# A change to a kernel

A Trainium2 kernel in raw Bass. Each change is traced through the code before it is run; then its result is given, and at the end why.

## The inputs

From the reference program:

~~~python
D_MODEL = 1024
BATCH = 1
SEQ = 512
DEPTH = 1
PLE_DIM = 256
ROPE_THETA = 500000.0
EPS = 1e-6
NEG_INF = -1e30
MIX_WIDTH = D_MODEL
MLA_V_DIM = 64
MLA_NOPE_DIM = 64
MLA_ROPE_DIM = 32
MLA_QK_DIM = MLA_NOPE_DIM + MLA_ROPE_DIM
MLA_WIDTH = MIX_WIDTH // 2
MLA_HEADS = MLA_WIDTH // MLA_V_DIM
MLA_Q_RANK = 3 * D_MODEL // 8
MLA_KV_RANK = 4 * MLA_V_DIM
Q_BLOCK = 128
DIL_HEAD_DIM = 64
DIL_WIDTH = MIX_WIDTH - MLA_WIDTH
DIL_HEADS = DIL_WIDTH // DIL_HEAD_DIM
DIL_ROT_DIM = DIL_HEAD_DIM // 4
DIL_PATTERNS = ((128, 1), (512, 4), (2048, 16))
IN_SPLITS = (MLA_Q_RANK, MLA_KV_RANK, MLA_ROPE_DIM, DIL_WIDTH, DIL_WIDTH, DIL_WIDTH)
IN_WIDTH = sum(IN_SPLITS)
PEER_KEYS = 128
PEER_EXPERTS = PEER_KEYS * PEER_KEYS
PEER_HEADS = 8
PEER_QDIM = 128
PEER_HALF = PEER_QDIM // 2
PEER_TOPK = 16
PEER_CHUNK = 128
_first_inputs = first_inputs
_narrow_inputs = first_inputs
DEPTH_2 = 2
ATT_HEADS = 8
ATT_KV_HEADS = 2
HEAD_DIM = 64
Q_RANK = 256
IDX_HEADS = 8
IDX_DIM = 64
def setup_inputs(seed=0):
    out = dict(first_inputs(seed))
    for name, value in second_inputs(seed + 1).items():
        if name != "x":
            out[name + "_2"] = value
    return out
def setup_inputs(seed=0):
    import zlib
    import numpy as np
    out = dict(_drawn_inputs(seed))
    spreads = {}
    factors = {'g_ple': 8.0,
     'g_mix_2': 8.0,
     'w_in_2': 3.166,
     'g_cq_2': 8.0,
     'w_q_up_2': 8.0,
     'w_iq_up_2': 8.0,
     'g_qn_2': 8.0,
     'g_kn_2': 8.0,
     'g_ik_2': 8.0,
     'conv_w_2': 8.0,
     'conv_b_2': 200.0,
     'i_bias_2': 200.0,
     'f_bias_2': 8.0,
     'g_mh_2': 8.0,
     'w_out_2': 3.197,
     'g_mlp_2': 8.0,
     'g_ple_2': 75.148,
     'w_ple_gate_2': 6.713,
     'b_ple_gate_2': 200.0}
    for name, (base, spread) in spreads.items():
        noise = np.random.default_rng([zlib.crc32(name.encode()), seed]).standard_normal(out[name].shape)
        drawn = base * np.exp(spread * noise) if base else spread * noise
        out[name] = __import__('jax').numpy.asarray(drawn.astype(out[name].dtype))
    for name, factor in factors.items():
        out[name] = (out[name] * factor).astype(out[name].dtype)
    return out
~~~

## The kernel

This version passes the check below. Parts that the changes do not touch are left out, as marked.

~~~python
from contextlib import ExitStack
import numpy as np
import concourse.bass as bass
from concourse import mybir
F32 = mybir.dt.float32
F32R = mybir.dt.float32r
I32 = mybir.dt.int32
U32 = mybir.dt.uint32
ALU = mybir.AluOpType
ACT = mybir.ActivationFunctionType
AX = mybir.AxisListType
P128 = 128
T = 512
NT = T // P128
D = 1024
ND = D // P128
EPS = 1e-6
NEG = -1e30
TAKEN = -3e38
PLE = 256
AREA, AREA_SMALL = 25300, 8800
QR, KVR, RR = 384, 256, 32
MH, NOPE, VD = 8, 64, 64
QK = NOPE + RR
IN1 = QR + KVR + RR + 3 * 512
NE, KEYS, PH, TOPK = 16384, 128, 8, 16
ETG = 8
IN2 = 2640
NSEL = 128
IDX_SCALE = (8 ** -0.5) * (64 ** -0.5)
DFF = 4096
GC = {}
def _cols(layout):
    at = 0
    for name, n in layout:
        GC[name] = at
        at += n
    GC["g_out2"] = GC["g_out"] + 4 if "g_out" in GC else 0
    return at
N_GAIN = _cols([("g_mix", 8), ("g_cq", 3), ("g_ckv", 2), ("g_out", 8), ("g_ffn", 8), ("g_ple", 8)]
# ... lines 41 to 43 left out
RC = {"g_final": 0}
# ... lines 45 to 49 left out
N_ROW = 1024 + 2 * 208
CC = {"ident": 0, "iota": 128, "before": 256, "upto": 768, "causal": 896, "head": 1408, "iota16": 1920,
      "cos_m": 1936, "sin_m": 2000, "cos_d": 2064, "sin_d": 2096, "inv": 2128}
N_CONST = 2136
# ... lines 54 to 65 left out
    pos = np.arange(T, dtype=np.float32)
    def tables(rot):
        inv = np.float32(500000.0) ** (-np.arange(0, rot, 2, dtype=np.float32) / np.float32(rot))
        ang = (pos[:, None] * inv[None, :]).astype(np.float64)
        return inv, [f(ang).astype(np.float32).reshape(NT, P128, -1).transpose(1, 0, 2).reshape(P128, -1)
                     for f in (np.cos, np.sin)]
# ... lines 72 to 78 left out
    bias = np.where(n > 0, np.log(np.maximum(n, 1)) * 8.0, NEG).astype(np.float32)
    return c, bias
def weight_plan(A):
    plan = []
    def add(name, W, c0, n, rows=None):
        r0, r1 = rows or (0, W.shape[0])
        for k in range(r0, r1, 512):
            m = min(512, r1 - k)
            plan.append((name, W[k:k + m, c0:c0 + n], m // P128, n))
# ... lines 88 to 93 left out
    for name in ("w_out", "w_peer_q"):
        for c in range(2):
            add(name, A[name], 512 * c, 512)
    def up(g):
        for u in range(ETG // 4):
            add("peer_uT", A["peer_uT"], (g * ETG + 4 * u) * 128, 512)
    ngroups = KEYS // ETG
    up(0)
    for g in range(ngroups):
        if g + 1 < ngroups:
            up(g + 1)
        for c in range(2):
            add("peer_v", A["peer_v"], 512 * c, 512, (g * ETG * 128, (g + 1) * ETG * 128))
    for c in range(2):
        add("w_gate", A["w_ple_gate"], 512 * c, 512)
        add("w_proj", A["w_ple_proj"], 512 * c, 512)
    for l in range(2):
        W = A["w_in_2"][l]
# ... lines 112 to 130 left out
class Engine:
    def __init__(self, key, own):
        self.key, self.own, self.count, self.items, self.waited = key, own, 0, [], {}
    def __call__(self, fn, after=(), own=None, mark=True, dma=None):
        need = {}
        def add(x):
            if x is None:
                return
            if isinstance(x, list):
                for y in x:
                    add(y)
            else:
                need[x[0]] = max(need.get(x[0], 0), x[1])
# ... lines 144 to 147 left out
        for k, v in need.items():
            if v > 0 and self.waited.get(k, 0) < v:
                self.waited[k] = v
                waits.append((k, v))
        if dma is not None:
            self.items.append((fn, waits, (dma[0], 16)))
            return dma
        if mark:
            self.count += 1
        self.items.append((fn, waits, (self.key, 1) if mark else None))
        return (self.key, self.count) if mark else None
    def emit(self, eng, sems):
        for fn, waits, inc in self.items:
            for k, v in waits:
                eng.wait_ge(sems[k], v)
            ins = fn(eng)
            if inc:
                ins.then_inc(sems[inc[0]], inc[1])
class Ring:
    def __init__(self, bufs):
        self.bufs, self.at = bufs, 0
        self.freed = [[] for _ in bufs]
    def take(self):
        i = self.at % len(self.bufs)
        self.at += 1
        assert self.freed[i] is not None, "taken before it was given back"
        f, self.freed[i] = self.freed[i], None
        return i, self.bufs[i], f
    def free(self, i, toks):
        self.freed[i] = toks
class Banks:
    def __init__(self, banks):
        self.banks, self.freed, self.at = banks, [[] for _ in banks], {}
    def take(self, among=tuple(range(8))):
        n = self.at.get(among, 0)
        self.at[among] = n + 1
        i = among[n % len(among)]
        assert self.freed[i] is not None, "bank taken before it was given back"
        f, self.freed[i] = self.freed[i], None
        return i, self.banks[i], f
    def free(self, i, toks):
        self.freed[i] = toks
def build(nc, A, stop=None):
    with ExitStack() as ctx:
        def sb(name, words, dt=F32):
            return ctx.enter_context(nc.sbuf_tensor(name, [P128, words], dt))
        H = sb("h", NT * D)[:, :].rearrange("p (t d) -> p t d", t=NT)
        X = tuple(sb(n, ND * T, F32R)[:, :].rearrange("p (c t) -> p c t", c=ND) for n in ("x_hi", "x_lo"))
        wraw = [sb(f"w_raw{i}", 2048) for i in range(2)]
        wspl = [(sb(f"w_hi{i}", 2048, F32R), sb(f"w_lo{i}", 2048, F32R)) for i in range(2)]
        con = sb("con", N_CONST)
# ... lines 199 to 203 left out
        def end_phase():
            while scope:
                scope.pop().__exit__(None, None, None)
        ctx.callback(end_phase)
        def phase(split):
            end_phase()
            arena.clear()
            def new(name, words, dt):
                c = nc.sbuf_tensor(f"{name}_{len(phases)}", [P128, words], dt)
                scope.append(c)
                return c.__enter__()
            phases.append(split)
            out = None
            if split:
                out = [tuple(new(f"f_{p}{i}", 4096, F32R)[:, :].rearrange("p (e t) -> p e t", e=8)
                             for p in ("hi", "lo")) for i in range(2)]
            arena.append(new("area", AREA_SMALL if split else AREA, F32))
            return out
        phases = []
        phase(False)
        banks = Banks([ctx.enter_context(nc.psum_tensor(f"bank{i}", [P128, 512], F32)) for i in range(8)])
        g_scratch = nc.dram_tensor("g_scratch", (KEYS, KEYS, T), F32, kind="Internal").ap()
        def ar(at, n):
            return arena[0][:, at:at + n]
        P, V, S, G, Q = (Engine(k, own) for k, own in
                         [("pe", False), ("dve", True), ("act", True), ("pool", True), ("sp", False)])
        sem_names = ["pe", "dve", "act", "pool", "sp"]
        dma_count = {}
        def dma(out, in_, sem, after=(), q=None):
            if sem not in dma_count:
                dma_count[sem] = 0
                sem_names.append(sem)
            dma_count[sem] += 16
            return (q or Q)(lambda e: e.dma_start(out, in_), after, dma=(sem, dma_count[sem]))
        ident = con[:, 0:128]
        def cst(name, n, p=P128):
            return con[0:p, CC[name]:CC[name] + n]
        t_h = dma(H, A["x"].rearrange("(t p) d -> p t d", p=P128), "h_in")
        t_con = dma(con[:, :], A["consts"], "con_in")
# ... lines 243 to 262 left out
        def take_w(name):
            if not fetched:
                fetch()
            got = fetched.pop(0)
            assert got[0] == name, (got[0], name)
            return got[1:]
        def give_w(si, toks):
            spl_ring.free(si, toks)
            fetch()
        state = {"turn": 0}
        def copy_out(dst, src, after):
            state["turn"] ^= 1
            if state["turn"]:
                return V(lambda e: e.tensor_copy(dst, src), after)
            return S(lambda e: e.activation(dst, src, ACT.Copy), after)
        def mm(out, lhsT, rhs, start, stop, after=(), mark=False):
            return P(lambda e: e.matmul(out, lhsT, rhs, start=start, stop=stop), after, mark=mark)
        def tp(out, in_, k, after=(), mark=False):
            return P(lambda e: e.transpose(out, in_, ident[0:k, 0:k]), after, mark=mark)
        def rstd_of(ss, width, out, tmp, after=()):
            a, b, c = tmp
            V(lambda e: e.tensor_scalar(a, ss, 1.0 / width, EPS, ALU.mult, ALU.add), after)
            t = (V.key, V.count)
            t = S(lambda e: e.activation(b, a, ACT.Sqrt), [t])
            V(lambda e: e.reciprocal(c, b), [t])
            V(lambda e: e.tensor_tensor(c, a, c, ALU.mult))
            V(lambda e: e.tensor_tensor(c, b, c, ALU.add))
            V(lambda e: e.tensor_scalar(c, c, 0.5, None, ALU.mult))
            return V(lambda e: e.reciprocal(out, c))
        st_ss, st_a, st_b, st_c, st_r = (stat[:, 64 * i:64 * i + 64] for i in range(5))
        st_mx, st_nm, st_sum = stat[:, 320:352], stat[:, 352:384], stat[:, 384:416]
        st_x = stat[:, 416:512]
        def norm_rows(srcs, width, junk, after):
            after = list(after) + last_x
            for t in range(NT):
                tok = S(lambda e, t=t: e.activation(junk[:, 0:width], srcs[t], ACT.Square,
                                                    accum_out=st_ss[:, t:t + 1]), after)
            return rstd_of(st_ss[:, 0:NT], width, st_r[:, 0:NT], (st_a[:, 0:NT], st_b[:, 0:NT], st_c[:, 0:NT]), [tok])
        last_x = []
        xfull = Ring([2048, 2560])
        def to_T(src_t, nd, dst, c_at, gname, after, free=(), scale=None):
            toks = []
            last_tp = [[], []]
            for t in range(NT):
                src = src_t[t]
                tok_x = after
                if scale is not None:
                    x = ar(1024 * (t % 2), nd * P128)
                    tok_x = [V(lambda e, t=t, x=x, src=src: e.tensor_scalar(x, src, scale[:, t:t + 1], None, ALU.mult),
                               list(after) + last_tp[t % 2])]
                    src = x
                for c0 in range(0, nd, 4):
                    n = min(4, nd - c0)
                    b, bank, bf = banks.take()
                    for c in range(n):
                        tk = tp(bank[:, c * 128:(c + 1) * 128], src[:, (c0 + c) * 128:(c0 + c + 1) * 128], 128,
                                list(tok_x) + bf + [t_con], mark=(c == n - 1))
                    hi, lo = (d[:, c_at + c0:c_at + c0 + n, t * 128:(t + 1) * 128] for d in dst)
                    inn = bank[:, 0:n * 128].rearrange("p (c t) -> p c t", c=n)
                    fi, fat, ff = xfull.take()
                    full = ar(fat, n * 128).rearrange("p (c t) -> p c t", c=n)
                    if gname is None:
                        t1 = V(lambda e, full=full, inn=inn: e.tensor_copy(full, inn), [tk] + ff + list(after))
                    else:
                        g = gain[:, GC[gname] + c0:GC[gname] + c0 + n].unsqueeze(2).to_broadcast([P128, n, 128])
                        t1 = V(lambda e, full=full, inn=inn, g=g: e.tensor_tensor(full, inn, g, ALU.mult),
                               [tk, t_gain] + ff + list(after))
                    banks.free(b, [t1])
                    t2 = S(lambda e, full=full, hi=hi: e.activation(hi, full, ACT.Copy), [t1] + list(free), own=False)
                    t3 = V(lambda e, full=full, hi=hi, lo=lo: e.tensor_tensor(lo, full, hi.bitcast(F32), ALU.subtract),
                           [t2] + list(free))
                    xfull.free(fi, [t3])
                    toks += [t2, t3]
                last_tp[t % 2] = [tk]
            last_x[:] = last_tp[0] + last_tp[1] + toks[-4:]
            return toks[-2:]
        def norm_T(srcs, nd, gname, after, free=(), c_at=0, gout=None):
            r = norm_rows(srcs, nd * P128, ar(0, 1024), after)
            return to_T(srcs, nd, X, c_at, gname, list(after) + [r], free, st_r)
        def gemm4(name, ntiles, n, x, tokens_out, evict, after, bias=None, k0=0):
            bb = [banks.take() for _ in range(4)]
            for i in range(ntiles):
                si, wh, wl, nk, tw = take_w(name)
                for g in range(4):
                    b, bank, bf = bb[g]
                    for k in range(nk):
                        xs = [p[:, k0 + k, :] for p in x]
                        if tokens_out:
                            st_ = [p[:, g * 128:(g + 1) * 128] for p in xs]
                            mv_ = [wh[:, k, 0:n], wl[:, k, 0:n]]
                            out = bank[:, 0:n]
                        else:
                            st_ = [wh[:, k, g * 128:(g + 1) * 128], wl[:, k, g * 128:(g + 1) * 128]]
                            mv_, out = xs, bank[:, :]
                        for a_, b_ in ((0, 1), (0, 0), (1, 0)):
                            first = i == 0 and k == 0 and (a_, b_) == (0, 1)
                            last = i == ntiles - 1 and k == nk - 1 and a_ == 1
                            tk = mm(out, st_[a_], mv_[b_], first, last and bias is None,
                                    (list(after) + bf if first else []) + tw, mark=(k == nk - 1 and a_ == 1))
                    if i == ntiles - 1:
                        if bias is not None:
                            tk = mm(out, con[0:1, CC["head"]:CC["head"] + 128], bias, False, True, after, mark=True)
                        banks.free(b, evict(g, bank, tk))
                k0 += nk
                give_w(si, [tk])
            return tk
        def rope(x1, x2, o1, o2, c, s, tmp, after=()):
            a, b, cc, d = tmp
            V(lambda e: e.tensor_tensor(a, x1, c, ALU.mult), after)
            V(lambda e: e.tensor_tensor(b, x2, s, ALU.mult), own=False)
            V(lambda e: e.tensor_tensor(cc, x2, c, ALU.mult), own=False)
            V(lambda e: e.tensor_tensor(d, x1, s, ALU.mult), own=False)
            V(lambda e: e.tensor_tensor(o1, a, b, ALU.subtract))
            return V(lambda e: e.tensor_tensor(o2, cc, d, ALU.add))
        SC, OB = (0, 1, 2, 3, 4, 5), (6, 7)
        def attend(heads, dv, prep, v, bias, scale, width, Pb, PTb, done, after):
            prob, ptr = Ring(Pb), Ring(PTb)
            units = [(h, qt) for h in range(heads) for qt in range(NT)]
            st, obank, qk_of = {}, {}, {0: prep(0)}
# ... lines 382 to 449 left out
        def scaled_out(dst, dv):
            def done(h, bank, tk):
                at = (h % 2) * 8
                r = st_x[:, 0:NT]
                V(lambda e: e.reciprocal(r, st_sum[:, at:at + NT]), [tk, (S.key, S.count)])
                return V(lambda e: e.tensor_tensor(dst(h), bank[:, 0:NT * dv].rearrange("p (t d) -> p t d", t=NT),
                                                   r.unsqueeze(2).to_broadcast([P128, NT, dv]), ALU.mult), [tk])
            return done
        def head_T(srcs, dst, after, free):
            n = srcs[0].shape[-1]
            b, bank, bf = banks.take(SC)
            for t in range(NT):
                tk = tp(bank[0:n, t * 128:(t + 1) * 128], srcs[t], 128, list(after) + bf, mark=(t == NT - 1))
            t2 = copy_out(dst[0:n, :], bank[0:n, :], [tk] + list(free))
            banks.free(b, [t2])
            return [t2]
        def soft_bufs(at):
            return [ar(at + 512 * j, 512) for j in range(4)], [ar(at + 2048 + 512 * j, 512) for j in range(3)]
        def finish_with(src, after):
            t = dma(A["out"].rearrange("(t p) d -> p t d", p=P128), src, "out_st", after=after)
            Q(lambda e: e.nop(), [t])
# ... lines 471 to 473 left out
        xt = norm_T([H[:, t, :] for t in range(NT)], ND, "g_mix", [t_h])
        lat = ar(3072, 4 * 672).rearrange("p (t n) -> p t n", t=NT)
        qkvd = ar(6656, 4 * 1536).rearrange("p (t n) -> p t n", t=NT)
        def to_proj(c0, n):
            def ev(t, bank, tk):
                toks = []
                for lo, hi, dst, off in ((0, 672, lat, 0), (672, IN1, qkvd, 672)):
                    a, b = max(lo, c0), min(hi, c0 + n)
                    if a < b:
                        toks.append(copy_out(dst[:, t, a - off:b - off], bank[:, a - c0:b - c0], [tk] + toks))
                return toks
            return ev
# ... lines 486 to 497 left out
        def ev_kv(c):
            def ev(t, bank, tk):
                src = bank[:, :].rearrange("p (h x) -> p h x", h=4)
                kd = ktok[:, t, c * 384:(c + 1) * 384].rearrange("p (h x) -> p h x", h=4)[:, :, 0:64]
                vd = vtok[:, t, c * 256:(c + 1) * 256].rearrange("p (h x) -> p h x", h=4)
                t1 = V(lambda e: e.tensor_copy(kd, src[:, :, 0:64]), [tk])
                return [t1, S(lambda e: e.activation(vd, src[:, :, 64:128], ACT.Copy), [tk, t1])]
            return ev
# ... lines 506 to 509 left out
        def cs(name, half, nh):
            v = con[:, CC[name]:CC[name] + NT * half].rearrange("p (t r) -> p t r", t=NT)
            return v.unsqueeze(2).to_broadcast([P128, NT, nh, half])
        def rv(x, nh, hd, lo, half):
            return x.rearrange("p t (h x) -> p t h x", h=nh)[:, :, :, lo:lo + half]
        def rt(nh, half):
            return [r[:, 0:NT * nh * half].rearrange("p (t h x) -> p t h x", t=NT, h=nh) for r in rtmp]
# ... lines 517 to 531 left out
        def prep_m(h):
            qd, kd = heads_at[h % 2]
            before_ = [(P.key, P.count)]
            ta = head_T([qtok[:, t, h * QK:(h + 1) * QK] for t in range(NT)], qd, [roped], before_)
            tb_ = head_T([ktok[:, t, h * QK:(h + 1) * QK] for t in range(NT)], kd, [roped], before_)
            return qd[0:QK, :], kd[0:QK, :], ta + tb_
# ... lines 538 to 542 left out
        tb = dma(dbias, A["dil_bias"].rearrange("(t p) k -> p t k", p=P128), "dbias_in", after=mla_end)
        pair = {}
        def prep_pairs(q_src, k_src, slots, after):
            def prep(h):
                if h % 2 == 0:
                    qd, kd = slots[h // 2 % 2]
                    before_ = [(P.key, P.count)]
                    ta = head_T(q_src(h // 2), qd, after, before_)
                    tb_ = head_T(k_src(h // 2), kd, after, before_) if k_src else []
                    pair[0] = (qd, kd, ta + tb_)
                qd, kd, tt = pair[0]
                lo = 64 * (h % 2)
                return qd[lo:lo + 64, :], kd[lo:lo + 64, :], tt
            return prep
# ... lines 557 to 566 left out
        def add_h(c):
            def ev(t, bank, tk):
                dst = H[:, t, c * 512:(c + 1) * 512]
                return [V(lambda e: e.tensor_tensor(dst, bank[:, :], dst, ALU.add), [tk])]
            return ev
# ... lines 572 to 576 left out
        xt = norm_T([H[:, t, :] for t in range(NT)], ND, "g_ffn", all_done(), all_done())
# ... lines 578 to 583 left out
        qtoks = [(V.key, V.count), (S.key, S.count)]
        sc = ar(7424, 2048).rearrange("p (l k) -> p l k", l=16)
        s2 = ar(9472, 2048).rearrange("p (l k) -> p l k", l=16)
        v16 = ar(11520, 256).rearrange("p (l k) -> p l k", l=16)
        i16 = ar(11776, 256).bitcast(U32).rearrange("p (l k) -> p l k", l=16)
        i16f = ar(12032, 256).rearrange("p (l k) -> p l k", l=16)
        cand = ar(7424, 2048).rearrange("p (h c) -> p h c", h=8)
        cnd2 = ar(9472, 2048).rearrange("p (h c) -> p h c", h=8)
        top = ar(12288, 128).rearrange("p (h k) -> p h k", h=8)
        pos = ar(12416, 128).bitcast(U32).rearrange("p (h k) -> p h k", h=8)
        pj = [ar(12544 + 128 * j, 128).bitcast(U32) for j in range(2)]
        pf = [ar(12800 + 128 * j, 128) for j in range(2)]
        sel = [ar(13056 + 128 * j, 128) for j in range(3)]
        selT = [ar(13440 + 512 * j, 512) for j in range(3)]
        iota16 = con[:, CC["iota16"]:CC["iota16"] + 16].unsqueeze(1).to_broadcast([P128, 128, 16])
        def top16(vals, idx, src, work, after=()):
            V(lambda e: e.max(vals[:, 0:8], src), after)
            V(lambda e: e.max_index(idx[:, 0:8], vals[:, 0:8], src))
            V(lambda e: e.match_replace(work, vals[:, 0:8], src, TAKEN), own=False)
            V(lambda e: e.max(vals[:, 8:16], work))
            return V(lambda e: e.max_index(idx[:, 8:16], vals[:, 8:16], work))
        def choose(t):
            for hh in range(4):
                b, bank, bf = banks.take()
                for j in range(2):
                    tk = mm(bank[:, j * 256:(j + 1) * 256], qpT[:, 2 * hh + j, t * 128:(t + 1) * 128], kbd, True, True,
                            qtoks + [t_kbd] + bf, mark=(j == 1))
                t2 = S(lambda e, hh=hh, bank=bank: e.activation(
                    sc[:, 4 * hh:4 * hh + 4, :].rearrange("p l k -> p (l k)"), bank[:, :], ACT.Copy),
                    [tk, (V.key, V.count)])
                banks.free(b, [t2])
            for l in range(16):
                top16(v16[:, l, :], i16[:, l, :], sc[:, l, :], s2[:, l, :], [t2])
            V(lambda e: e.tensor_copy(i16f.rearrange("p l k -> p (l k)"), i16.rearrange("p l k -> p (l k)")))
            vv = v16.rearrange("p (h s) k -> p h s k", s=2)
            V(lambda e: e.tensor_tensor(cand.rearrange("p h (a b) -> p h a b", a=16),
                                        vv[:, :, 0, :].unsqueeze(3).to_broadcast([P128, 8, 16, 16]),
                                        vv[:, :, 1, :].unsqueeze(2).to_broadcast([P128, 8, 16, 16]), ALU.add))
            for h in range(8):
                top16(top[:, h, :], pos[:, h, :], cand[:, h, :], cnd2[:, h, :])
            posf = pos.rearrange("p h k -> p (h k)")
            V(lambda e: e.tensor_scalar(pj[0], posf, 4, None, ALU.logical_shift_right))
            V(lambda e: e.tensor_scalar(pj[1], posf, 15, None, ALU.bitwise_and))
            for j in range(2):
                V(lambda e, j=j: e.tensor_copy(pf[j], pj[j]))
                eq = s2.rearrange("p l k -> p (l k)").rearrange("p (a b) -> p a b", b=16)
                V(lambda e, j=j: e.tensor_tensor(eq, pf[j].unsqueeze(2).to_broadcast([P128, 128, 16]), iota16,
                                                 ALU.is_equal))
                eq4 = s2.rearrange("p l k -> p (l k)").rearrange("p (h a b) -> p h a b", h=8, b=16)
                iv = i16f.rearrange("p (h s) k -> p h s k", s=2)[:, :, j, :].unsqueeze(2).to_broadcast([P128, 8, 16, 16])
                V(lambda e, eq4=eq4, iv=iv: e.tensor_tensor(eq4, eq4, iv, ALU.mult))
                V(lambda e, j=j, eq=eq: e.tensor_reduce(sel[j], eq, AX.X, ALU.add), [(P.key, P.count)])
            gt = sel[2].rearrange("p (h k) -> p h k", h=8)
            t1 = V(lambda e: e.tensor_tensor(gt, top, top[:, :, 0:1].to_broadcast([P128, 8, 16]), ALU.subtract),
                   [(P.key, P.count)])
            t1 = S(lambda e: e.activation(gt, gt, ACT.Exp), [t1])
            V(lambda e: e.tensor_reduce(st_x[:, 8:16], gt, AX.X, ALU.add), [t1])
            V(lambda e: e.reciprocal(st_x[:, 8:16], st_x[:, 8:16]))
            t1 = V(lambda e: e.tensor_tensor(gt, gt, st_x[:, 8:16].unsqueeze(2).to_broadcast([P128, 8, 16]), ALU.mult))
            b, bank, bf = banks.take()
            for j in range(3):
                tk = tp(bank[:, j * 128:(j + 1) * 128], sel[j], 128, [t1] + bf, mark=(j == 2))
            for j in range(3):
                t2 = V(lambda e, j=j, t=t: e.tensor_copy(selT[j][:, t * 128:(t + 1) * 128],
                                                         bank[:, j * 128:(j + 1) * 128]), [tk])
            banks.free(b, [t2])
        for t in range(NT):
            choose(t)
        TB = 64
        gs = Ring([ar(17024, 8192)])
        ohr = Ring([(ar(3072 + 1024 * j, 512), ar(3584 + 1024 * j, 512)) for j in range(4)])
        iota = con[:, 128:256]
        stores = []
        for tb in range(T // TB):
            si, gbuf, gfree = gs.take()
            g3 = gbuf.rearrange("p (i t) -> p i t", t=TB)
            for q in range(TB // 4):
                oi, (oh2, oh1), ofree = ohr.take()
                for j in range(4):
                    tt = tb * TB + q * 4 + j
                    V(lambda e, tt=tt, j=j, oh2=oh2: e.tensor_scalar(
                        oh2[:, j * 128:(j + 1) * 128], iota, selT[1][:, tt:tt + 1], None, ALU.is_equal),
                      ofree, own=(j == 0 and q == 0))
                    tv = V(lambda e, tt=tt, j=j, oh1=oh1: e.tensor_scalar(
                        oh1[:, j * 128:(j + 1) * 128], iota, selT[0][:, tt:tt + 1], selT[2][:, tt:tt + 1],
                        ALU.is_equal, ALU.mult), ofree, own=False)
                b, bank, bf = banks.take()
                for j in range(4):
                    tk = mm(bank[:, j * 128:(j + 1) * 128], oh2[:, j * 128:(j + 1) * 128],
                            oh1[:, j * 128:(j + 1) * 128], True, True, [tv] + bf, mark=(j == 3))
                ohr.free(oi, [tk])
                out = g3[:, :, q * 4:q * 4 + 4].rearrange("p i t -> p t i")
                t2 = S(lambda e, out=out, bank=bank: e.activation(out, bank[:, :].rearrange("p (t i) -> p t i", t=4),
                                                                  ACT.Copy), [tk] + gfree, own=False)
                banks.free(b, [t2])
            ts = dma(g_scratch[:, :, tb * TB:(tb + 1) * TB].rearrange("a b t -> b a t"), g3, "g_st", after=[t2])
            gs.free(si, [ts])
            stores = [ts]
        peer_begin = all_done() + stores
        F_ = phase(True)
        act_b = Ring([ar(3072 + 512 * j, 512) for j in range(3)])
        gring = Ring([ar(4608 + 2048 * j, 2048) for j in range(2)])
        f_free = [[], []]
        ngroups = KEYS // ETG
        def split_f(full, hi, lo, after, free):
            t1 = S(lambda e: e.activation(hi, full, ACT.Copy), list(after) + list(free), own=False)
            return t1, G(lambda e: e.tensor_tensor(lo, full, hi.bitcast(F32), ALU.subtract), [t1] + list(free),
                         own=False)
        def up(g):
            toks = []
            for u in range(ETG // 4):
                e0 = g * ETG + 4 * u
                gi, gb, gf = gring.take()
                gv = gb.rearrange("p (i t) -> p i t", t=T)
                tg = dma(gv, g_scratch[e0:e0 + 4, :, :].rearrange("a b t -> b a t"), f"g{gi}_in",
                         after=gf + peer_begin)
                def ev(j, bank, tk, u=u, gv=gv, tg=tg):
                    ai, ab, af = act_b.take()
                    t1 = S(lambda e: e.activation(ab, bank[:, :], ACT.Gelu), [tk] + af + peer_begin, own=False)
                    t2 = V(lambda e: e.tensor_tensor(ab, ab, gv[:, j, :], ALU.mult), [t1, tg], own=False)
                    fh, fl = (f[:, 4 * u + j, :] for f in F_[g % 2])
                    t3, t4 = split_f(ab, fh, fl, [t2], f_free[g % 2])
                    act_b.free(ai, [t4])
                    toks[:] = [t3, t4, t2]
                    return [t1]
                gemm4("peer_uT", 2, 512, X, False, ev, [])
                gring.free(gi, [toks[2]])
            return toks[0:2]
        def down(g, ready):
            for c in range(2):
                def ev(t, bank, tk, c=c):
                    dst = H[:, t, c * 512:(c + 1) * 512]
                    return [V(lambda e: e.tensor_tensor(dst, bank[:, :], dst, ALU.add), [tk], own=False)]
                tk = gemm4("peer_v", 2, 512, F_[g % 2], True, ev, ready)
            f_free[g % 2] = [tk]
        nxt = up(0)
        for g in range(ngroups):
            ready = nxt
            if g + 1 < ngroups:
                nxt = up(g + 1)
            down(g, ready)
        if stop == "peer":
# ... lines 726 to 740 left out
                def ev_gate(t, bank, tk):
                    si, buf, f = sg.take()
                    t1 = S(lambda e: e.activation(buf, bank[:, :], ACT.Sigmoid), [tk] + f + list(after))
                    gates[t] = (si, buf, t1)
                    return [t1]
                gemm4("w_gate", 2, 512, X, True, ev_gate, xt + ([t_b] if bias_src is not None else []),
                      bias=None if bias_src is None else br[0:1, c * 512:(c + 1) * 512])
                def ev_proj(t, bank, tk, c=c):
                    si, buf, t1 = gates[t]
                    dst = H[:, t, c * 512:(c + 1) * 512]
                    t2 = V(lambda e: e.tensor_tensor(buf, bank[:, :], buf, ALU.mult), [tk, t1])
                    t3 = V(lambda e: e.tensor_tensor(dst, dst, buf, ALU.add))
                    sg.free(si, [t3])
                    return [t2]
# ... lines 755 to 774 left out
        MAGIC = 12582912.0
# ... lines 776 to 782 left out
        PI_LO = 3.1415925
# ... lines 784 to 790 left out
        def cs2(x, nh):
            return x.rearrange("p (t r) -> p t r", t=NT).unsqueeze(2).to_broadcast([P128, NT, nh, 8])
        mask = lambda qt: cst("causal", 512)[:, (3 - qt) * 128:512]
        before = lambda rt: cst("before", 512)[:, (3 - rt) * 128:512]
        ones = cst("before", 128)
        causal_w = lambda qt: (qt + 1) * 128
        def layer(l):
# ... lines 798 to 857 left out
            def head_norm(x, nh, gname, after):
                sq = ar(21324 + 1024, NT * nh * 64).rearrange("p (t h d) -> p t h d", t=NT, h=nh)
                n = NT * nh
                V(lambda e: e.tensor_tensor(sq, x, x, ALU.mult), after)
                V(lambda e: e.tensor_reduce(st_ss[:, 0:n].rearrange("p (t h) -> p t h", t=NT), sq, AX.X, ALU.add))
                rstd_of(st_ss[:, 0:n], 64, st_r[:, 0:n], (st_a[:, 0:n], st_b[:, 0:n], st_c[:, 0:n]))
                r = st_r[:, 0:n].rearrange("p (t h) -> p t h", t=NT).unsqueeze(3).to_broadcast([P128, NT, nh, 64])
                V(lambda e: e.tensor_tensor(x, x, r, ALU.mult))
                g = row[:, RC[f"{gname}_0"] - 1024:RC[f"{gname}_0"] - 1024 + 64]
                g = g.unsqueeze(1).unsqueeze(1).to_broadcast([P128, NT, nh, 64])
                V(lambda e: e.tensor_tensor(x, x, g, ALU.mult), [t_row])
            def head_rope(x, nh, after=()):
                tm = [ar(21324 + 256 * j, 256)[:, 0:NT * nh * 8].rearrange("p (t h x) -> p t h x", t=NT, h=nh)
                      for j in range(4)]
                x1, x2 = x[:, :, :, 0:8], x[:, :, :, 8:16]
                return rope(x1, x2, x1, x2, cs2(cos2, nh), cs2(sin2, nh), tm, list(after) + [t_rope])
# ... lines 874 to 956 left out
            def prep_a(h):
                if h % 2 == 0:
                    qd = qslots[h // 2 % 2]
                    pair[0] = (qd, head_T([aq[:, t, h * 64:h * 64 + 128] for t in range(NT)], qd, [prep],
                                          [(P.key, P.count)]))
                qd, tt = pair[0]
                lo = 64 * (h % 2)
                return qd[lo:lo + 64, :], kT[lo:lo + 64, h // 4, :], tt
# ... lines 965 to 985 left out
            F_ = phase(True)
# ... lines 987 to 994 left out
                    def ev_relu(g, bank, tk, c=c):
                        bi, fb, ff = relu_b.take()
                        t1 = S(lambda e: e.activation(fb, bank[:, :], ACT.Relu), [tk] + ff + begin, own=False)
                        t2 = V(lambda e: e.tensor_tensor(fb, fb, fb, ALU.mult), [t1], own=False)
                        fh, fl = (f[:, 4 * c + g, :] for f in mid)
                        t3, t4 = split_f(fb, fh, fl, [t2], mid_free[q % 2])
                        relu_b.free(bi, [t4])
                        done_[:] = [t3, t4]
                        return [t1]
# ... lines 1004 to 1014 left out
            def spread(h):
                i, buf, f = lfb.take()
                fr = list(f) + list(start)
                for rt in range(NT):
                    V(lambda e, rt=rt: e.tensor_scalar(buf[:, 384 + rt * 128:512 + rt * 128], cst("upto", 128),
                                                       lf[:, rt, h:h + 1], None, ALU.mult), fr, own=(rt == 0))
                    if rt < NT - 1:
                        V(lambda e, rt=rt: e.tensor_scalar(buf[:, rt * 128:(rt + 1) * 128], ones,
                                                           lf[:, rt, h:h + 1], None, ALU.mult), fr, own=False)
                lfm[h] = (i, buf, (V.key, V.count))
# ... lines 1025 to 1111 left out
def emit_all(nc, ctx, sem_names, P, V, S, G, Q):
    sems = {n: ctx.enter_context(nc.semaphore(f"s_{n}")) for n in sem_names}
    block = ctx.enter_context(nc.Block())
    @block.sync
    def _(e):
        Q.emit(e, sems)
    @block.tensor
    def _(e):
        P.emit(e, sems)
    @block.vector
    def _(e):
        V.emit(e, sems)
    @block.scalar
    def _(e):
        S.emit(e, sems)
    @block.gpsimd
    def _(e):
        G.emit(e, sems)
def host_arrays(i):
    def col(v):
        return np.asarray(v, np.float32).reshape(-1, P128).T
# ... lines 1133 to 1159 left out
def kernel(**inputs):
# ... lines 1161 to 1164 left out
    for name, a in host_arrays({k: np.asarray(v) for k, v in inputs.items()}).items():
        a = np.ascontiguousarray(a)
        arrays[name + "_dram"] = a
        aps[name] = nc.dram_tensor(name + "_dram", a.shape, mybir.dt.from_np(a.dtype), kind="ExternalInput").ap()
    out = nc.dram_tensor("out_dram", (T, D), F32, kind="ExternalOutput").ap()
# ... lines 1170 to 1174 left out
~~~

## The check

Each version is built for the chip and then run in the instruction-level simulator with its race detector on. The run must end, and the outputs must be finite and agree with the reference within bounds. A version can fail by a data race, a semaphore race, a deadlock, NaN or inf, wrong values, a read of memory that it has not written, or a refusal by the build. The simulator fills memory that was never written with NaN and refuses most reads of bytes that still belong to an earlier tile. The race detector takes semaphore waits and drains, with what follows from them, as order. Queue order serves between TensorE's matmuls and transposes, except in the row-tile case below; on another engine it does not order a compute instruction's write after an earlier compute instruction's read, whatever the distance. It also counts as data races, when nothing orders them, two engines on one PSUM bank and 32-partition quadrant, reads included; two matmuls from different row tiles of one tiling mode into one bank and quadrant; and two Pool instructions in which different Q7 cores both read or both write the same 16 partitions, the cores being counted from each operand's start partition. A wait on an engine's compute instruction covers its earlier compute instructions. Most reads of SBUF or PSUM bytes last written under another tensor's name are refused, padding included.

## Change 1, to the kernel above

~~~diff
--- before.py
+++ after.py
@@ -18,6 +18,7 @@
 NEG = -1e30
 TAKEN = -3e38
 PLE = 256
+AHEAD_CHOOSE, AHEAD_GATES = 24, 4
 AREA, AREA_SMALL = 25300, 8800
 QR, KVR, RR = 384, 256, 32
 MH, NOPE, VD = 8, 64, 64
@@ -98,9 +99,10 @@
         for u in range(ETG // 4):
             add("peer_uT", A["peer_uT"], (g * ETG + 4 * u) * 128, 512)
     ngroups = KEYS // ETG
-    up(0)
+    for g in range(0, ngroups, 2):
+        up(g)
     for g in range(ngroups):
-        if g + 1 < ngroups:
+        if g + 1 < ngroups and (g + 1) % 2:
             up(g + 1)
         for c in range(2):
             add("peer_v", A["peer_v"], 512 * c, 512, (g * ETG * 128, (g + 1) * ETG * 128))
@@ -222,6 +224,7 @@
         phases = []
         phase(False)
         banks = Banks([ctx.enter_context(nc.psum_tensor(f"bank{i}", [P128, 512], F32)) for i in range(8)])
+        a_scratch = nc.dram_tensor("a_scratch", (KEYS // 2, KEYS, T), F32, kind="Internal").ap()
         g_scratch = nc.dram_tensor("g_scratch", (KEYS, KEYS, T), F32, kind="Internal").ap()
         def ar(at, n):
             return arena[0][:, at:at + n]
@@ -339,8 +342,12 @@
         def norm_T(srcs, nd, gname, after, free=(), c_at=0, gout=None):
             r = norm_rows(srcs, nd * P128, ar(0, 1024), after)
             return to_T(srcs, nd, X, c_at, gname, list(after) + [r], free, st_r)
-        def gemm4(name, ntiles, n, x, tokens_out, evict, after, bias=None, k0=0):
-            bb = [banks.take() for _ in range(4)]
+        def gemm4(*args, **kw):
+            for tk in gemm4_steps(*args, **kw):
+                pass
+            return tk
+        def gemm4_steps(name, ntiles, n, x, tokens_out, evict, after, bias=None, k0=0, among=tuple(range(8))):
+            bb = [banks.take(among) for _ in range(4)]
             for i in range(ntiles):
                 si, wh, wl, nk, tw = take_w(name)
                 for g in range(4):
@@ -363,9 +370,10 @@
                         if bias is not None:
                             tk = mm(out, con[0:1, CC["head"]:CC["head"] + 128], bias, False, True, after, mark=True)
                         banks.free(b, evict(g, bank, tk))
+                    if g == 3:
+                        give_w(si, [tk])
+                    yield tk
                 k0 += nk
-                give_w(si, [tk])
-            return tk
         def rope(x1, x2, o1, o2, c, s, tmp, after=()):
             a, b, cc, d = tmp
             V(lambda e: e.tensor_tensor(a, x1, c, ALU.mult), after)
@@ -596,31 +604,39 @@
         sel = [ar(13056 + 128 * j, 128) for j in range(3)]
         selT = [ar(13440 + 512 * j, 512) for j in range(3)]
         iota16 = con[:, CC["iota16"]:CC["iota16"] + 16].unsqueeze(1).to_broadcast([P128, 128, 16])
-        def top16(vals, idx, src, work, after=()):
-            V(lambda e: e.max(vals[:, 0:8], src), after)
-            V(lambda e: e.max_index(idx[:, 0:8], vals[:, 0:8], src))
-            V(lambda e: e.match_replace(work, vals[:, 0:8], src, TAKEN), own=False)
-            V(lambda e: e.max(vals[:, 8:16], work))
-            return V(lambda e: e.max_index(idx[:, 8:16], vals[:, 8:16], work))
-        def choose(t):
+        def top16(lists):
+            t1 = [V(lambda e, v=v, s=s: e.max(v[:, 0:8], s), w, own=False) for v, i, s, k, w in lists]
+            for (v, i, s, k, w), t in zip(lists, t1):
+                V(lambda e, v=v, s=s, i=i: e.max_index(i[:, 0:8], v[:, 0:8], s), [t], own=False)
+            t2 = [V(lambda e, v=v, s=s, k=k: e.match_replace(k, v[:, 0:8], s, TAKEN), [t], own=False)
+                  for (v, i, s, k, w), t in zip(lists, t1)]
+            t3 = [V(lambda e, v=v, k=k: e.max(v[:, 8:16], k), [t], own=False)
+                  for (v, i, s, k, w), t in zip(lists, t2)]
+            for (v, i, s, k, w), t in zip(lists, t3):
+                V(lambda e, v=v, k=k, i=i: e.max_index(i[:, 8:16], v[:, 8:16], k), [t], own=False)
+        def key_scores(t):
             for hh in range(4):
-                b, bank, bf = banks.take()
+                b, bank, bf = banks.take((4, 5, 6, 7))
                 for j in range(2):
                     tk = mm(bank[:, j * 256:(j + 1) * 256], qpT[:, 2 * hh + j, t * 128:(t + 1) * 128], kbd, True, True,
                             qtoks + [t_kbd] + bf, mark=(j == 1))
                 t2 = S(lambda e, hh=hh, bank=bank: e.activation(
                     sc[:, 4 * hh:4 * hh + 4, :].rearrange("p l k -> p (l k)"), bank[:, :], ACT.Copy),
-                    [tk, (V.key, V.count)])
+                    [tk] + chosen)
                 banks.free(b, [t2])
-            for l in range(16):
-                top16(v16[:, l, :], i16[:, l, :], sc[:, l, :], s2[:, l, :], [t2])
+            return t2
+        chosen = []
+        def choose(t, t2):
+            top16([(v16[:, l, :], i16[:, l, :], sc[:, l, :], s2[:, l, :], [t2, (V.key, V.count)])
+                   for l in range(16)])
             V(lambda e: e.tensor_copy(i16f.rearrange("p l k -> p (l k)"), i16.rearrange("p l k -> p (l k)")))
             vv = v16.rearrange("p (h s) k -> p h s k", s=2)
             V(lambda e: e.tensor_tensor(cand.rearrange("p h (a b) -> p h a b", a=16),
                                         vv[:, :, 0, :].unsqueeze(3).to_broadcast([P128, 8, 16, 16]),
                                         vv[:, :, 1, :].unsqueeze(2).to_broadcast([P128, 8, 16, 16]), ALU.add))
-            for h in range(8):
-                top16(top[:, h, :], pos[:, h, :], cand[:, h, :], cnd2[:, h, :])
+            tc_ = (V.key, V.count)
+            top16([(top[:, h, :], pos[:, h, :], cand[:, h, :], cnd2[:, h, :], [tc_]) for h in range(8)])
+            chosen[:] = [(V.key, V.count)]
             posf = pos.rearrange("p h k -> p (h k)")
             V(lambda e: e.tensor_scalar(pj[0], posf, 4, None, ALU.logical_shift_right))
             V(lambda e: e.tensor_scalar(pj[1], posf, 15, None, ALU.bitwise_and))
@@ -632,59 +648,94 @@
                 eq4 = s2.rearrange("p l k -> p (l k)").rearrange("p (h a b) -> p h a b", h=8, b=16)
                 iv = i16f.rearrange("p (h s) k -> p h s k", s=2)[:, :, j, :].unsqueeze(2).to_broadcast([P128, 8, 16, 16])
                 V(lambda e, eq4=eq4, iv=iv: e.tensor_tensor(eq4, eq4, iv, ALU.mult))
-                V(lambda e, j=j, eq=eq: e.tensor_reduce(sel[j], eq, AX.X, ALU.add), [(P.key, P.count)])
+                V(lambda e, j=j, eq=eq: e.tensor_reduce(sel[j], eq, AX.X, ALU.add), sel_free)
             gt = sel[2].rearrange("p (h k) -> p h k", h=8)
             t1 = V(lambda e: e.tensor_tensor(gt, top, top[:, :, 0:1].to_broadcast([P128, 8, 16]), ALU.subtract),
-                   [(P.key, P.count)])
+                   sel_free)
             t1 = S(lambda e: e.activation(gt, gt, ACT.Exp), [t1])
             V(lambda e: e.tensor_reduce(st_x[:, 8:16], gt, AX.X, ALU.add), [t1])
             V(lambda e: e.reciprocal(st_x[:, 8:16], st_x[:, 8:16]))
-            t1 = V(lambda e: e.tensor_tensor(gt, gt, st_x[:, 8:16].unsqueeze(2).to_broadcast([P128, 8, 16]), ALU.mult))
-            b, bank, bf = banks.take()
+            return V(lambda e: e.tensor_tensor(gt, gt, st_x[:, 8:16].unsqueeze(2).to_broadcast([P128, 8, 16]),
+                                               ALU.mult))
+        sel_free = []
+        def turn_choice(t, t1):
+            b, bank, bf = banks.take((4, 5, 6, 7))
             for j in range(3):
                 tk = tp(bank[:, j * 128:(j + 1) * 128], sel[j], 128, [t1] + bf, mark=(j == 2))
             for j in range(3):
                 t2 = V(lambda e, j=j, t=t: e.tensor_copy(selT[j][:, t * 128:(t + 1) * 128],
                                                          bank[:, j * 128:(j + 1) * 128]), [tk])
             banks.free(b, [t2])
-        for t in range(NT):
-            choose(t)
+            sel_free[:] = [tk]
+            return t2
         TB = 64
         gs = Ring([ar(17024, 8192)])
-        ohr = Ring([(ar(3072 + 1024 * j, 512), ar(3584 + 1024 * j, 512)) for j in range(4)])
-        iota = con[:, 128:256]
+        ohr = Ring([(ar(at, 512), ar(at + 512, 512)) for at in (2048, 14976, 16000)])
+        iota4 = con[:, 128:256].unsqueeze(1).to_broadcast([P128, 4, 128])
         stores = []
-        for tb in range(T // TB):
-            si, gbuf, gfree = gs.take()
-            g3 = gbuf.rearrange("p (i t) -> p i t", t=TB)
-            for q in range(TB // 4):
-                oi, (oh2, oh1), ofree = ohr.take()
-                for j in range(4):
-                    tt = tb * TB + q * 4 + j
-                    V(lambda e, tt=tt, j=j, oh2=oh2: e.tensor_scalar(
-                        oh2[:, j * 128:(j + 1) * 128], iota, selT[1][:, tt:tt + 1], None, ALU.is_equal),
-                      ofree, own=(j == 0 and q == 0))
-                    tv = V(lambda e, tt=tt, j=j, oh1=oh1: e.tensor_scalar(
-                        oh1[:, j * 128:(j + 1) * 128], iota, selT[0][:, tt:tt + 1], selT[2][:, tt:tt + 1],
-                        ALU.is_equal, ALU.mult), ofree, own=False)
-                b, bank, bf = banks.take()
-                for j in range(4):
-                    tk = mm(bank[:, j * 128:(j + 1) * 128], oh2[:, j * 128:(j + 1) * 128],
-                            oh1[:, j * 128:(j + 1) * 128], True, True, [tv] + bf, mark=(j == 3))
-                ohr.free(oi, [tk])
-                out = g3[:, :, q * 4:q * 4 + 4].rearrange("p i t -> p t i")
-                t2 = S(lambda e, out=out, bank=bank: e.activation(out, bank[:, :].rearrange("p (t i) -> p t i", t=4),
-                                                                  ACT.Copy), [tk] + gfree, own=False)
-                banks.free(b, [t2])
-            ts = dma(g_scratch[:, :, tb * TB:(tb + 1) * TB].rearrange("a b t -> b a t"), g3, "g_st", after=[t2])
-            gs.free(si, [ts])
-            stores = [ts]
+        def dense_gates(t, ready, background):
+            for tb in range(2 * t, 2 * t + 2):
+                si, gbuf, gfree = gs.take()
+                g3 = gbuf.rearrange("p (i t) -> p i t", t=TB)
+                for q in range(TB // 4):
+                    oi, (oh2, oh1), ofree = ohr.take()
+                    tt = tb * TB + q * 4
+                    def of(j, tt=tt):
+                        return selT[j][:, tt:tt + 4].unsqueeze(2).to_broadcast([P128, 4, 128])
+                    o2, o1 = (o.rearrange("p (t i) -> p t i", t=4) for o in (oh2, oh1))
+                    ta = V(lambda e, o1=o1, a=of(0): e.tensor_tensor(o1, iota4, a, ALU.is_equal), [ready] + ofree,
+                           own=False)
+                    tv = V(lambda e, o2=o2, a=of(1): e.tensor_tensor(o2, iota4, a, ALU.is_equal), ofree, own=False)
+                    tg = G(lambda e, o1=o1, a=of(2): e.tensor_tensor(o1, o1, a, ALU.mult), [ta, ready], own=False)
+                    b, bank, bf = banks.take((4, 5, 6, 7))
+                    for j in range(4):
+                        tk = mm(bank[:, j * 128:(j + 1) * 128], oh2[:, j * 128:(j + 1) * 128],
+                                oh1[:, j * 128:(j + 1) * 128], True, True, [tv, tg] + bf, mark=(j == 3))
+                    ohr.free(oi, [tk])
+                    out = g3[:, :, q * 4:q * 4 + 4].rearrange("p i t -> p t i")
+                    t2 = S(lambda e, out=out, bank=bank: e.activation(
+                        out, bank[:, :].rearrange("p (t i) -> p t i", t=4), ACT.Copy), [tk] + gfree, own=False)
+                    banks.free(b, [t2])
+                    background(q)
+                ts = dma(g_scratch[:, :, tb * TB:(tb + 1) * TB].rearrange("a b t -> b a t"), g3, "g_st", after=[t2])
+                gs.free(si, [ts])
+                stores[:] = [ts]
+        ngroups = KEYS // ETG
+        pre_begin = xt + last_x + [(P.key, P.count), (S.key, S.count), (V.key, V.count)]
+        pre_b = Ring([ar(512 * j, 512) for j in range(4)])
+        pre_stores = {}
+        def ahead():
+            for g in range(0, ngroups, 2):
+                for u in range(ETG // 4):
+                    e0 = g // 2 * ETG + 4 * u
+                    def ev(j, bank, tk, e0=e0):
+                        ai, ab, af = pre_b.take()
+                        t1 = S(lambda e: e.activation(ab, bank[:, :], ACT.Gelu), [tk] + af + pre_begin, own=False)
+                        ts = dma(a_scratch[e0 + j], ab, f"a_st{ai}", after=[t1])
+                        pre_b.free(ai, [ts])
+                        pre_stores[ai] = ts
+                        return [t1]
+                    yield from gemm4_steps("peer_uT", 2, 512, X, False, ev, [], among=(0, 1, 2, 3))
+        work_ahead = ahead()
+        def steps(n):
+            for _ in range(n):
+                next(work_ahead, None)
+        tsc = key_scores(0)
+        for t in range(NT):
+            tch = choose(t, tsc)
+            steps(AHEAD_CHOOSE)
+            tt_ = turn_choice(t, tch)
+            if t + 1 < NT:
+                tsc = key_scores(t + 1)
+            dense_gates(t, tt_, lambda q: steps(1) if q % AHEAD_GATES == AHEAD_GATES - 1 else None)
+        steps(10 ** 6)
+        stores = stores + list(pre_stores.values())
         peer_begin = all_done() + stores
         F_ = phase(True)
-        act_b = Ring([ar(3072 + 512 * j, 512) for j in range(3)])
-        gring = Ring([ar(4608 + 2048 * j, 2048) for j in range(2)])
+        act_b = Ring([ar(2048 + 512 * j, 512) for j in range(3)])
+        gring = Ring([ar(3584 + 2048 * j, 2048) for j in range(2)])
+        aring = Ring([ar(1024 * j, 1024) for j in range(2)])
         f_free = [[], []]
-        ngroups = KEYS // ETG
         def split_f(full, hi, lo, after, free):
             t1 = S(lambda e: e.activation(hi, full, ACT.Copy), list(after) + list(free), own=False)
             return t1, G(lambda e: e.tensor_tensor(lo, full, hi.bitcast(F32), ALU.subtract), [t1] + list(free),
@@ -706,7 +757,21 @@
                     act_b.free(ai, [t4])
                     toks[:] = [t3, t4, t2]
                     return [t1]
-                gemm4("peer_uT", 2, 512, X, False, ev, [])
+                if g % 2:
+                    gemm4("peer_uT", 2, 512, X, False, ev, [])
+                else:
+                    for j in range(0, 4, 2):
+                        ai, ab, af = aring.take()
+                        a2 = ab.rearrange("p (e t) -> p e t", e=2)
+                        at = g // 2 * ETG + 4 * u + j
+                        ta = dma(a2, a_scratch[at:at + 2].rearrange("e p t -> p e t"), f"a{ai}_in",
+                                 after=af + peer_begin)
+                        t2 = V(lambda e, a2=a2, gv=gv, j=j: e.tensor_tensor(a2, a2, gv[:, j:j + 2, :], ALU.mult),
+                               [ta, tg], own=False)
+                        fh, fl = (f[:, 4 * u + j:4 * u + j + 2, :] for f in F_[g % 2])
+                        t3, t4 = split_f(a2, fh, fl, [t2], f_free[g % 2])
+                        aring.free(ai, [t4])
+                        toks[:] = [t3, t4, t2]
                 gring.free(gi, [toks[2]])
             return toks[0:2]
         def down(g, ready):
~~~

### Trace

1. Hunks in order.
   - Constants `AHEAD_CHOOSE, AHEAD_GATES = 24, 4`.
   - `weight_plan`: `peer_uT` for even groups comes first, odd groups stay in the loop.
   - `a_scratch` in DRAM, 64 x 128 x 512.
   - `gemm4` becomes a wrapper over the generator `gemm4_steps`, with `among` choosing banks.
   - `top16` works over lists. `choose` splits into `key_scores`, `choose` and `turn_choice`, on banks 4-7.
   - `dense_gates`: `ohr` moves, one-hots are built four tokens at a time, and a Pool multiply is added.
   - `ahead`: `pre_b` at 0-2048, banks 0-3, semaphores `a_st0..3`.
   - The split phase moves `act_b` and `gring`, and adds `aring` with `a0_in`, `a1_in`.
   - `up`: even groups read `a_scratch` back.

2. Weight order. `take_w` asserts names only, so order inside `peer_uT` matters. The plan gives g=0,2,...,14, each with two u and two tiles (1024 rows by 512). `ahead` consumes exactly that. Then the plan at g=0 has up(1), v(0); at g=1 v(1); at g=2 up(3), v(2). The kernel runs up(0) without weights, up(1), down(0), up(2) without weights, down(1), up(3). At g=15 only v(15) remains. The orders agree. `fetch` is left out, but it follows the plan.

3. `gemm4_steps`. Do the wrapper and the moved `give_w` keep the tokens? `give_w(si, [tk])` runs at `g == 3`, after any bias matmul and after `banks.free`, with the same tk as before. `yield tk` follows, and the wrapper returns the last one. Yields: 8 x 2 x 2 x 4 = 128. The driver takes 24 x 4 = 96 plus 4 x 2 x 4 = 32, and `steps(10 ** 6)` drains the generator. No other weight user runs while it is suspended.

4. Banks. A suspended product holds banks 0-3 with `freed = None`. Everything interleaved takes `(4, 5, 6, 7)`: `key_scores`, `turn_choice`, `dense_gates`. Each gives its bank back before the next take. All eight are free when the default tuple returns in up(1). The next product's `first` matmul waits on `bf`, the Gelu token of that bank. Reader and writer of each bank are therefore chained.

5. `top16`, first trip. The first `max` calls wait on t2 and on the V count taken while the list is built, so everything V did before is complete. The sixteen `max` calls write disjoint slices. `max_index` and `match_replace` wait on their own list's token; `max` on the work area waits on t2 of that list; the last `max_index` waits on t3. Could the second stage overwrite `v[:, 0:8]` under a reader? It writes only 8:16. The next `tensor_copy` carries own order (the default for V; the few lines of `__call__` that apply it are left out), so cand's alias of `sc` and `cnd2`'s alias of `s2` come after all readers. The head call waits on `tc_`, the cand add.

6. `sc` rewritten early. key_scores(1) is issued before choose(0)'s results are all used: does S overwrite live bytes at 7424? It waits on `chosen`, the V count after the last head `max_index`. After that V uses `s2`, `i16f`, `top`, `pos`, but no `cand`. At t=0 `chosen` is empty, and the removed V wait is replaced through tk, because the matmul waits on `qtoks`, which holds the V count.

7. `sel`. The removed `(P.key, P.count)` waits become `sel_free`. At t=0 it is empty, but V already waited on S, which waited on P. At t=1 it holds the three transposes' last marked token, exactly P's readers of `sel`. P completes matmuls in program order, by the Trainium skill's TensorE page. The `gt` Exp follows V's write, and the returned normalisation token gates the transposes.

8. Area bytes (words). `pre_b` 0-2048, ohr[0] 2048-3072, selT 13440-14976, ohr[1] 14976-16000, ohr[2] 16000-17024, gs 17024-25216 under 25300. `ohr` used to lie over 3072-7168; it now avoids that range while key scores are still needed. Where `qpT` and `kbd` lie is left out, so no exact overlap can be formed; the printed neighbours `sc` at 7424 and the old `ohr` range fit that move. Old contents of 2048-3072 were `xfull`, with readers on V and S; V's first write there waits on `ready`, downstream of later work on both.

9. `dense_gates`, q=0. V writes o1 after `[ready] + ofree`, then o2. Pool multiplies o1 in place after `[ta, ready]`. The matmuls wait on `[tv, tg]`. At q=3 slot 0 returns; `ofree` is the matmul token, and P had waited on Pool, so V's overwrite is after Pool's accesses. Does the Pool multiply break a rule? All operands are SBUF from partition 0, float32, 128 partitions with step-zero broadcast, and the cores match their partitions. `of(0)` is evaluated at the call, so there is no late binding. The product oh2.T @ oh1 has the same values as the former compare-and-multiply.

10. Gate stores. S writes g3 after `gfree`, the single buffer's store. Each store is therefore complete before the next is issued, so `g_st` never has two in flight. tb runs 0,1 | 2,3 | ... | 7 and `stores[:]` ends on the last value.

11. `ahead` buffers. Is `pre_b` still in use by the norm? `pre_begin` holds `xt`, `last_x` and the P, S, V counts, all before Gelu writes 0-2048. Slot ai is rewritten only after `af`, its store's full count, on its own semaphore `a_st{ai}`. `a_scratch[e0 + j]` runs from 0 to 56+4+3 = 63, within 64. `e0` is bound by default.

12. Across `phase(True)`. `stores + list(pre_stores.values())` covers the last store of all four slots, and earlier ones were waited on at reuse. `aring` DMAs wait on `peer_begin`, so the DRAM reads follow the writes by completion semaphore, as the DMA page of the Trainium skill requires. `all_done` is not printed; Pool's gate multiplies are covered through P's waits, and S's last gate copies through the stores. New area: aring 0-2048, act_b 2048-3584, gring 3584-7680, under 8800.

13. Even `up`. For g=14, u=1, j=2, `at` = 56+4+2 = 62, slice 62:64. a2 is [128, 2, 512], `gv[:, j:j + 2, :]` the same. V waits on `[ta, tg]`; S splits into hi after t2; Pool writes lo after t1 and `f_free`. The slot is freed by t4, which follows S and V, so the next `a{ai}_in` starts after the old count was waited on. `gring` is freed by the second V multiply, which covers the first. `toks[0:2]` are the last S and Pool tokens of the group, covering earlier ones. F_[0] for g=2 waits on down(0)'s tk. F_ bytes first written here follow DMA waits on `peer_begin`.

14. Hang? Every wait names an instruction issued earlier in the build, and each engine queue keeps that order, Q's `a_st` stores among weight loads included. No cycle can form from these lines.

15. Forecast. No fault was found. The riskiest access is the early rewrite of `sc` under `cand`, closed by `[tk] + chosen`; next is the read-back of `a_scratch`, closed by `after=af + peer_begin`. What remains is the unprinted place of `qpT` and any hidden use of the removed `iota` or of the old `top16`. A pass is expected.

Verdict before the run: it passes the check (chance of passing: 86 in 100).

### Result

The version passed the check.

## Why change 1 passed

A near version was refused by the build:

~~~text
AssertionError: bank taken before it was given back
  line 1236, in kernel: build(nc, aps)
  line 730, in build: dense_gates(t, tt_, lambda q: steps(1) if q % AHEAD_GATES == AHEAD_GATES - 1 else None)
  line 690, in dense_gates: b, bank, bf = banks.take()
  line 187, in take: assert self.freed[i] is not None, "bank taken before it was given back"
~~~

From that version to this one:

~~~diff
--- before.py
+++ after.py
@@ -347,6 +347,6 @@
                 pass
             return tk
-        def gemm4_steps(name, ntiles, n, x, tokens_out, evict, after, bias=None, k0=0):
-            bb = [banks.take() for _ in range(4)]
+        def gemm4_steps(name, ntiles, n, x, tokens_out, evict, after, bias=None, k0=0, among=tuple(range(8))):
+            bb = [banks.take(among) for _ in range(4)]
             for i in range(ntiles):
                 si, wh, wl, nk, tw = take_w(name)
@@ -617,5 +617,5 @@
         def key_scores(t):
             for hh in range(4):
-                b, bank, bf = banks.take()
+                b, bank, bf = banks.take((4, 5, 6, 7))
                 for j in range(2):
                     tk = mm(bank[:, j * 256:(j + 1) * 256], qpT[:, 2 * hh + j, t * 128:(t + 1) * 128], kbd, True, True,
@@ -660,5 +660,5 @@
         sel_free = []
         def turn_choice(t, t1):
-            b, bank, bf = banks.take()
+            b, bank, bf = banks.take((4, 5, 6, 7))
             for j in range(3):
                 tk = tp(bank[:, j * 128:(j + 1) * 128], sel[j], 128, [t1] + bf, mark=(j == 2))
@@ -688,5 +688,5 @@
                     tv = V(lambda e, o2=o2, a=of(1): e.tensor_tensor(o2, iota4, a, ALU.is_equal), ofree, own=False)
                     tg = G(lambda e, o1=o1, a=of(2): e.tensor_tensor(o1, o1, a, ALU.mult), [ta, ready], own=False)
-                    b, bank, bf = banks.take()
+                    b, bank, bf = banks.take((4, 5, 6, 7))
                     for j in range(4):
                         tk = mm(bank[:, j * 128:(j + 1) * 128], oh2[:, j * 128:(j + 1) * 128],
@@ -716,5 +716,5 @@
                         pre_stores[ai] = ts
                         return [t1]
-                    yield from gemm4_steps("peer_uT", 2, 512, X, False, ev, [])
+                    yield from gemm4_steps("peer_uT", 2, 512, X, False, ev, [], among=(0, 1, 2, 3))
         work_ahead = ahead()
         def steps(n):
~~~

The likeliest break was bank ownership. `ahead` is a generator: `yield tk` suspends `gemm4_steps` in the middle of a product, with its four banks taken and `self.freed[i]` still `None`. Between two `next` calls the builder runs `key_scores`, `turn_choice` and `dense_gates`, which take banks themselves.

In the passing version the suspended product takes `among=(0, 1, 2, 3)` and the interleaved code takes `(4, 5, 6, 7)`. `Banks.take` picks only from the `among` tuple it is given, with one counter per tuple, so neither rotation reaches the other's banks. Each interleaved take is followed by `banks.free` before the next one, and each product frees its four banks in its last tile's steps before the next product takes them.

The near version used plain `banks.take()` in all of these places, one rotation over eight banks. With a product open, the takes in `dense_gates` walked round to a bank it still held, and the builder's assertion stopped the build: "bank taken before it was given back", raised from `dense_gates`. All five differing places only set the `among` sets.

The deciding rule is the code's own assertion in `Banks.take`, named by the message. That version yields no program, so nothing of it reaches a chip; a chip run of the passing version is not run.

The trace in hindsight. The forecast was right. Step 4 decided it: a suspended product holds banks 0-3 as `None`, and everything interleaved uses 4-7. The closing step instead ranked the early rewrite of `sc` as riskiest; the near version failed on banks.

In step 6, "At t=0 `chosen` is empty" refers to the first call, `key_scores(0)`, the only one that has it empty.

The counts hold: 8 x 2 x 2 x 4 = 128 yields, 24 x 4 + 4 x 2 x 4 = 128 steps, `a_scratch` index up to 63.

Steps 2, 5, 8 and 12 rest partly on left-out lines (`fetch`, `__call__`, the places of `qpT` and `kbd`, `all_done`); the simulator pass settles those doubts for the simulator.

To carry over. When a product is turned into a generator whose steps are interleaved with other code, check that resources it holds across a `yield`, here PSUM banks, cannot be reached by the takes made while it is suspended.
